# A change to a kernel

A Trainium2 kernel in raw Bass. Each change is traced through the code before it is run; then its result is given, and at the end why.

## The inputs

From the reference program:

~~~python
D_MODEL = 1024
BATCH = 1
SEQ = 256
DEPTH = 4
N_MIXERS = 3
HEAD_DIM = 64
N_HEADS = 12
MIX_WIDTH = N_HEADS * HEAD_DIM
N_MEM = 256
N_MEM_HEADS = 4
MEM_WIDTH = N_MEM_HEADS * HEAD_DIM
ROPE_DIM = HEAD_DIM // 4
ROPE_THETA = 500000.0
POS_OFFSET_RANGE = 8192
IDX_HEADS = 8
IDX_DIM = 64
TOPK_MAX = 256
QBLOCK_A = 64
DIL_PAIRS = ((128, 1), (512, 4), (2048, 16))
B_GROUP_HEADS = 4
B_V_DIM = MIX_WIDTH // B_GROUP_HEADS
MOBA_BLOCK = 256
MOBA_TOPK = 3
QBLOCK_C = 16
D_FF = -(-8 * D_MODEL // (3 * 256)) * 256
ALPHA = (2 * DEPTH) ** 0.25
BETA = (8 * DEPTH) ** -0.25
LN_EPS = 1e-5
WIDTH_A = 3 * MIX_WIDTH + IDX_HEADS * IDX_DIM + IDX_HEADS + IDX_DIM + MEM_WIDTH
WIDTH_BC = 3 * MIX_WIDTH + MEM_WIDTH
DEPTH_2 = 2
PLE_DIM = 256
DA_HEADS = 4
DA_V = 2 * HEAD_DIM
DA_QK = DA_HEADS * 2 * HEAD_DIM
DA_WIDTH = DA_HEADS * DA_V
MLA_HEADS = 8
MLA_NOPE = 64
MLA_ROPE = 32
MLA_V = 64
MLA_Q_RANK = 256
MLA_KV_RANK = 128
MLA_WIDTH = MLA_HEADS * MLA_V
SW_HEADS = 8
SW_KV_HEADS = 2
def setup_inputs(seed=0):
    out = dict(first_inputs(seed))
    for name, value in second_inputs(seed + 1).items():
        if name != "x":
            out[name + "_2"] = value
    return out
def setup_inputs(seed=0):
    import zlib
    import numpy as np
    out = dict(_drawn_inputs(seed))
    spreads = {}
    factors = {'mem_ln_g': 8.0,
     'idx_kn_g': 5.959,
     'idx_kn_b': 6.708,
     'mla_q_norm_2': 5.75,
     'mla_kv_norm_2': 2.772,
     'sw_sinks_2': 5.228}
    for name, (base, spread) in spreads.items():
        noise = np.random.default_rng([zlib.crc32(name.encode()), seed]).standard_normal(out[name].shape)
        drawn = base * np.exp(spread * noise) if base else spread * noise
        out[name] = __import__('jax').numpy.asarray(drawn.astype(out[name].dtype))
    for name, factor in factors.items():
        out[name] = (out[name] * factor).astype(out[name].dtype)
    return out
~~~

## The kernel

This version passes the check below. Parts that the changes do not touch are left out, as marked.

~~~python
import math
from contextlib import ExitStack
import numpy as np
import concourse.bass as bass
from concourse import mybir
F32 = mybir.dt.float32
F32R = mybir.dt.float32r
I32 = mybir.dt.int32
ALU = mybir.AluOpType
ACT = mybir.ActivationFunctionType
AX = mybir.AxisListType
P = 128
T = 2
N = T * P
D = 1024
DEPTH = 4
HD = 64
# ... lines 18 to 20 left out
IDXH = 8
# ... lines 22 to 28 left out
MLA_K = 96
BIAS_HEADS = DA_H + SW_H
REL_BUCKETS = 32
# ... lines 32 to 35 left out
CAUSAL = 384
# ... lines 37 to 49 left out
def t5_bucket_rows():
# ... lines 51 to 53 left out
    half = REL_BUCKETS // 2
# ... lines 55 to 62 left out
def shape_constants():
# ... lines 64 to 66 left out
        both = np.concatenate([keep(q0, k0), keep(q1, k1)], 1)
        return np.where(both, 0.0, NEG).astype(np.float32)
    masks = np.stack([
# ... lines 70 to 87 left out
class Phase:
    def __init__(self, kind, layer=None, chunks=None, t_need=0, batches=None, steps=None, block=None,
                 stage_need=0, bias_need=0, fn=None, n=None, incs=1, act_taken=0, dve_taken=0,
                 act_need=0, src=None, dst=None, low=None, z=None, gain=None, head=None,
                 heads=None, first=0, steps_before=0, index_before=0):
        self.kind = kind
        self.layer = layer
        self.chunks = chunks
        self.t_need = t_need
        self.batches = batches
        self.steps = steps
        self.block = block
        self.stage_need = stage_need
        self.bias_need = bias_need
        self.fn = fn
        self.n = n
        self.incs = incs
        self.act_taken = act_taken
        self.dve_taken = dve_taken
        self.act_need = act_need
        self.src = src
        self.dst = dst
        self.low = low
        self.z = z
        self.gain = gain
        self.head = head
        self.heads = heads
        self.first = first
        self.steps_before = steps_before
        self.index_before = index_before
class Batch:
    def __init__(self, b, moves, dst, split, after, hi=0):
        self.b = b
        self.moves = moves
        self.dst = dst
        self.split = split
        self.after = after
        self.hi = hi
class Chunk:
    def __init__(self, c, index, acts, k_tiles, col, width, how, dst, eng, count, act_taken,
                 dve_taken_before, stage_before, bank, free_when):
        self.c = c
        self.index = index
        self.acts = acts
        self.k_tiles = k_tiles
        self.col = col
        self.width = width
        self.how = how
        self.dst = dst
        self.eng = eng
        self.count = count
        self.act_taken = act_taken
        self.dve_taken_before = dve_taken_before
        self.stage_before = stage_before
        self.bank = bank
        self.free_when = free_when
        self.units = []
        self.last = None
class Unit:
    def __init__(self, u, k0, nk, chunk, weight):
        self.u = u
        self.k0 = k0
        self.nk = nk
        self.chunk = chunk
        self.weight = weight
        self.pre = []
        self.gain = None
# ... lines 155 to 160 stand in the diff
        self.q = q
        self.k = k
        self.v = v
        self.out = out
        self.width = width
        self.dv = dv
        self.scale = scale
        self.flavour = flavour
        self.mask = mask
        self.heads_out = heads_out
        self.pre = pre
        self.v_taken = v_taken
        self.bias_row = bias_row
        self.maps = len(q)
        self.s = 0
        self.i = 0
        self.bank = 0
        self.free_when = []
        self.before = []
        self.fill = []
        self.tb = []
        self.mixed = 0
        self.normal = 0
        self.pool_normal = 0
        self.ahead = []
class Turn:
    def __init__(self, b, j, blocks):
# ... lines 188 to 193 stand in the diff
        self.g = g
        self.b = b
        self.stage = None
class Plan:
    def __init__(self):
        self.phases = []
        self.units = []
        self.chunks = []
        self.n_t = 0
        self.n_hi = 0
        self.n_steps = 0
        self.n_stage = 0
        self.n_taken = {"dve": 0, "act": 0}
        self.n_index = 0
        self.n_mixed = 0
        self.n_normal = 0
        self.n_pool_normal = 0
        self.n_bias = 0
        self.block = 1
        self.k_ready = {"x": [0] * 8, "h": [0] * (FF // P), "s": [0] * 4, "s2": [0] * 4,
                        "mixed": [0] * 8}
        self.out_ready = [0] * 8
        self.bank_held = [None] * 4
        self.pair = 1
        self.fixed_pair = None
    def take_banks(self, bank, n, then):
        waits = []
        for b in range(bank, bank + n):
            if self.bank_held[b] is not None and self.bank_held[b] not in waits:
                waits.append(self.bank_held[b])
            self.bank_held[b] = then
        return waits
    def add(self, kind, **kw):
        ph = Phase(kind, **kw)
        self.phases.append(ph)
        return ph
    def batch(self, source, moves, dst, split, after):
        b = Batch(self.n_t, moves, dst, split, after)
        self.n_t += 1
# ... lines 233 to 236 left out
    def split_batches(self, source, k0, nk, dst, d0, after):
        out = []
        for k in range(0, nk, 4):
            m = min(4, nk - k)
            for t in range(T) if m > 2 else (None,):
# ... lines 242 to 244 left out
                out.append(self.batch(source, moves, (dst, d0 + k, m, P, t), True, when))
            for j in range(m):
                self.k_ready[dst][d0 + k + j] = self.n_t
                if dst == "s" and d0 + k + j >= 2:
                    self.k_ready["s2"][d0 + k + j - 2] = self.n_t
        return out
    def half_batches(self, source, half, dst, after):
        k = 4 * half
        out = [self.batch(source, [(source, t, (k + j) * P, P) for j in range(4)], (dst, k, 4, P, t), True, after[t])
               for t in range(T)]
        self.k_ready[dst][k:k + 4] = [self.n_t] * 4
        return out
    def head_batches(self, source, cols, width, dst, d0, after):
# ... lines 258 to 263 left out
    def open_chunk(self, weight, k_tiles, acts, spec, index, before=None):
        col, width, how, dst = spec
# ... lines 266 to 270 left out
        bank = 2 * self.pair
# ... lines 272 to 286 left out
    def linear(self, weight, k_tiles, acts, chunks, before=None, gains=None):
        ph = self.add("linear", chunks=[])
        for ci, spec in enumerate(chunks):
            ch = self.open_chunk(weight, k_tiles, acts, spec, ci, before)
            ph.chunks.append(ch)
            if ci == 0:
                ch.units[0].gain = gains
        return ph
# ... lines 295 to 300 left out
    def attention(self, steps, layer=None, fill=(), fill_steps=1):
        ph = self.add("attention", t_need=self.n_t, steps=steps, layer=layer, block=self.block, first=self.n_steps,
                      index_before=self.n_index, bias_need=self.n_bias, stage_need=self.n_stage)
# ... lines 304 to 308 left out
        def scores_of(i):
            s = steps[i]
            s.s, s.i = self.n_steps, i
            self.n_steps += 1
            if s.pre is not None:
                s.before = s.pre()
# ... lines 315 to 324 left out
        for i, s in enumerate(steps):
            ahead = 1 if s.maps > 2 or fill and i < fill_steps else 2
            while scored <= min(i + ahead, len(steps) - 1):
                s.ahead.append(scores_of(scored))
                scored += 1
            self.fixed_pair = fill_pair
            while len(s.fill) < per_step and (waiting or opened):
                if not opened:
                    weight, k_tiles, acts, spec = waiting.pop(0)
                    opened += self.open_chunk(weight, k_tiles, acts, spec, 0).units
                s.fill.append(opened.pop(0))
# ... lines 336 to 339 left out
            if self.block == 1:
# ... lines 341 to 345 left out
                for _, tile, _, _ in s.out:
                    self.out_ready[tile] = s.s + 1
            for j in range(1 if s.flavour in ("dilated", "differential") else s.maps):
                s.tb.append(Turn(self.n_t, j, 3 if s.width == CAUSAL else 4))
                self.n_t += 1
        assert not waiting and not opened
        return ph
def plan(w):
# ... lines 354 to 357 left out
    def norm(gain, fn, source, rest="norm_rest", between=None):
# ... lines 359 to 363 left out
        ph = p.stage(rest, gain=gain, incs=2)
        gain.stage = ph.n
        p_gains.append(gain)
        after = norm_src()
# ... lines 368 to 371 left out
        return ("stage", p.n_stage)
    def norm_src():
        return [("stage", p.n_stage - 1), ("stage", p.n_stage)]
    def taken(n=None):
# ... lines 376 to 382 stand in the diff
    p.linear(w["w_mem_kv"][0], 8, "x", [(0, 512, "mem_kv", 0)], second)
    p.add("tables")
    for l in range(1, DEPTH):
        p.linear(w["w_mem_kv"][l], 8, "x", [(0, 512, "mem_kv", l)])
# ... lines 387 to 391 left out
    for l in range(DEPTH):
        kind, j = l % 3, l // 3
        width = 3144 if kind == 0 else 2560
        qm = 2888 if kind == 0 else 2304
        win = (w["w_in_a"], w["w_in_b"], w["w_in_c"])[kind][j]
        src = ("U", width, 0)
        v_a = (2 * MIX, 512)
        load = dict(layer=l, steps_before=p.n_steps)
        if kind == 0:
            lin_copy(win, src, [(2304, 292), (2596, 292)], before=second)
            p.stage("rope_index", src=src, layer=j)
            lin_copy(win, src, [(0, 512)])
            p.add("load_mem_kv", **load)
# ... lines 405 to 414 stand in the diff
            fill = [(win, 8, "x", (2048, 256, "copy", (src, 2048))), (win, 8, "x", (qm, 256, "copy", (src, qm)))]
        else:
            lin_copy(win, src, [(0, 512), (512, 512), (1024, 512)], before=second)
            p.add("load_mem_kv", **load)
            p.stage("rope_heads", src=src)
            lin_copy(win, src, [v_a])
            fill = [(win, 8, "x", (2048, 512, "copy", (src, 2048)))]
            if kind == 1:
                lin_copy(win, src, [(2048, 512)])
# ... lines 424 to 427 left out
        p.transpose(p.head_batches(src, [P * i for i in range(6)], P, "QT", 0, roped)
                    + p.head_batches(src, [MIX + P * i for i in range(6)], P, "KT", 0, roped))
        def memory_tiles(l=l, src=src, qm=qm, v_all=v_all):
            return (p.head_batches(src, [qm, qm + P], P, "QT", 6, ("acc_taken_dve", v_all))
                    + p.head_batches("MKV", [0, P], P, "KT", 6, ("mem_kv_landed", 16 * (l + 1))))
        def pair(i, src, col, tile, **kw):
            return Step(q=[(i, HD * m, HD) for m in range(2)], k=[(i, HD * m, HD) for m in range(2)],
                        v=[(src, col + HD * m, HD, m, 0, HD * m) for m in range(2)], out=[(0, tile, 0, P)], **kw)
        if kind == 1:
            def dilated(b):
                whole, part = 3 * (b // 2) + 2 * (b % 2), 3 * (b // 2) + 1
                at = HD * (b % 2)
                return Step(q=[(2 * g + b // 2, at, HD) for g in range(3)],
                            k=[(2 * g + b // 2, at, HD) for g in range(3)],
                            v=[(src, 2 * MIX + P * whole, P, 0, 0, 0), (src, 2 * MIX + P * part + at, HD, 0, 1, at)],
                            out=[(0, whole, 0, P), (1, part, at, at + HD)], flavour="dilated", v_taken=v_now)
            steps = [dilated(b) for b in range(4)]
        else:
            steps = [pair(i, src, 2 * MIX + P * i, i, mask="selected" if kind == 0 else "causal",
# ... lines 447 to 451 left out
        p.linear(w["w_out"][l], 8, "mixed", [(c, n, "residual", c) for c, n in column_chunks(0, D)], gains=g)
        second = norm(g, "layer_norm", "x")
        chunks, before = [], dict(second)
# ... lines 455 to 461 left out
        for i, (c, n) in enumerate(widths):
            chunks += [(c, n, "silu", ("G",)), (FF + c, n, "up", i)]
            if i:
                before[(2 * i + 1, 0)] = h_batches(i - 1)
        p.linear(w["w_gate_up"][l], 8, "x", chunks, before)
        g = ln_gain("ln2_g", "ln2_b", l)
        k_last = widths[-1][0] // P
        p.linear(w["w_down"][l], FF // P, "h", [(c, n, "residual", c) for c, n in column_chunks(0, D)],
# ... lines 470 to 475 left out
    for l in range(DEPTH_2):
        win = w["w_in_2"][l]
        g = ln_gain("norm_pre_2", None, l)
        p.units[-1].late_gain = g
# ... lines 480 to 482 left out
        def branch(weight, mixed, first, between=()):
# ... lines 484 to 491 left out
        lin_copy(win, da, [(0, 512), (512, 512), (1024, 512)], before=second)
# ... lines 493 to 546 left out
def build(nc, a, out):
# ... lines 548 to 551 left out
    with ExitStack() as ctx:
        def sb(name, shape, dt=F32):
            return ctx.enter_context(nc.sbuf_tensor(name, shape, dt))
        def sem(name):
            return ctx.enter_context(nc.semaphore(name))
# ... lines 557 to 576 left out
        sums = sb("sums", [P, 2, 4])
# ... lines 578 to 580 left out
        with att:
            def sba(name, shape, dt=F32):
                return att.enter_context(nc.sbuf_tensor(name, shape, dt))
            U = sba("U", [P, 7488])
            QT = sba("QT", [P, 8, N])
            KT = sba("KT", [P, 8, N])
            L = sba("L", [P, 2 * 3 * CAUSAL])
# ... lines 588 to 594 left out
        ctx.enter_context(nc.sbuf_tensor("attention_or_ffn", [P, 7488 + 4096 + 6 * CAUSAL + 1024], F32))
        first = ExitStack()
        with first:
            masks = first.enter_context(nc.sbuf_tensor("masks", [P, 4, CAUSAL], F32))
            selected = first.enter_context(nc.sbuf_tensor("selected", [P, CAUSAL], F32))
            scores = first.enter_context(nc.sbuf_tensor("scores", [P, CAUSAL], F32))
# ... lines 601 to 606 left out
        ctx.enter_context(nc.sbuf_tensor("first_or_second", [P, 4 * CAUSAL + 2 * CAUSAL + T * 512 + T * P], F32))
# ... lines 608 to 611 left out
        ops = ctx.enter_context(nc.psum_tensor("ops", [P, 2, 512], F32))
        S = {n: sem(n) for n in (
            "ident_landed", "prologue_landed", "x_landed", "mem_landed", "lambda_terms", "lambda_exp", "angles",
            "trig_done", "rel_ready", "rel_rows_made", "rel_rows_saved", "mem_kv_saved",
            "mem_kv_landed", "bias_landed", "ple_landed", "out_landed", "hi_ready", "lo_ready",
            "unit_used", "acc_taken_dve", "acc_taken_act", "t_ready", "t_hi", "t_taken", "stage",
            "scores_ready", "logits_ready", "max_ready", "probs_ready", "mixed_ready", "pv_ready",
# ... lines 619 to 623 left out
        def rows(src):
            if src == "x":
                return x[:]
            if src == "tmp":
                return tmp[:].rearrange("p (t c) -> p t c", t=T)
            if src == "H":
                return H[:]
            if src == "Y":
                return gain[:, :, 1, :]
            if src == "KI":
                return KI[:].rearrange("p (t c) -> p t c", t=T)
            if src == "MKV":
                return MKV[:].rearrange("p (t c) -> p t c", t=T)
            name, cols, off = src
            buf = {"U": U, "tmp": tmp}[name]
            if name == "tmp":
                off = 0
            return buf[:, off:off + T * cols].rearrange("p (t c) -> p t c", t=T)
# ... lines 642 to 649 left out
        def batch_dst(b, buf):
            _, d0, m, width, t = b.dst
# ... lines 652 to 654 left out
        def batch_src(b):
            _, _, m, width, t = b.dst
# ... lines 657 to 685 left out
        def _(sp):
# ... lines 687 to 697 left out
            sp.dma_start(rows("tmp"), a["mem"][0].rearrange("(t p) d -> p t d", p=P)).then_inc(S["mem_landed"], 16)
# ... lines 699 to 716 left out
        def _(pool):
# ... lines 718 to 738 left out
            for ph in p.phases:
                if ph.kind == "linear":
                    for ch in ph.chunks:
                        for u in ch.units:
                            split_unit(u.u + AHEAD)
                elif ph.kind == "attention":
# ... lines 745 to 750 left out
        def _(act):
            def split_unit(n):
                if n >= len(p.units):
                    return
                u = p.units[n]
# ... lines 756 to 758 left out
                nc.scalar.copy(w_hi[:, n % SPLIT, 0:u.nk, 0:u.chunk.width],
                               raw[:, n % RAW, 0:u.nk, 0:u.chunk.width]).then_inc(S["hi_ready"], 1)
            def batch_hi(b):
                act.wait_ge(S["t_ready"], b.b + 1)
                hi, _, _ = act_split(b.dst[0])
                nc.scalar.copy(batch_dst(b, hi), batch_src(b)).then_inc(S["t_hi"], 1)
# ... lines 765 to 776 left out
            def take_chunk(ch):
                act.wait_ge(S["unit_used"], ch.last + 1)
                act.wait_ge(S["stage"], ch.stage_before)
                if ch.how == "silu":
                    fn = ACT.Silu
                    if ch.dst[0] == "G":
                        dst = G[:, :, 0:ch.width]
                        if ch.index:
                            act.wait_ge(S["acc_taken_dve"], ch.dve_taken_before)
                    else:
                        src, col = ch.dst
                        dst = rows(src)[:, :, col:col + ch.width]
                else:
                    fn = ACT.Sigmoid
                    _, _, col = ch.dst
                    dst = rows("tmp")[:, :, col:col + ch.width]
                    act.wait_ge(S["acc_taken_dve"], ch.dve_taken_before)
                nc.scalar.activation(dst, acc[:, ch.bank:ch.bank + 2, 0:ch.width], fn).then_inc(S["acc_taken_act"], 1)
            def after_unit(u):
# ... lines 796 to 801 stand in the diff
                if s.flavour == "sinks":
                    nc.scalar.activation(sink_exp[:, slot, :], sink_exp[:, slot, :], ACT.Exp)
                for m in range(1 if s.flavour == "dilated" else s.maps):
                    for t in range(T):
                        part = lg[:, :, tile_cols(s, t)] if s.flavour == "dilated" else lg[:, m, tile_cols(s, t)]
# ... lines 807 to 817 left out
            def output_hi(s):
                act.wait_ge(S["pv_ready"], s.s + 1)
                for half, tile, p0, p1 in s.out:
                    hi, _ = act_tile("mixed", tile)
                    ins = nc.scalar.copy(hi[p0:p1], ops[p0:p1, s.s % 2, N * half:N * half + N])
                ins.then_inc(S["out_hi"], 1)
            for ph in p.phases:
                if ph.kind == "linear":
                    for ch in ph.chunks:
# ... lines 827 to 832 stand in the diff
                    nc.scalar.activation(small[:, 0, 4:8], small[:, 0, 0:4], ACT.Exp).then_inc(S["lambda_exp"], 1)
                    act.wait_ge(S["angles"], 1)
                    nc.scalar.activation(trig[:].rearrange("p s t f -> p (s t f)"), L[:, 640:736],
                                         ACT.Sin).then_inc(S["trig_done"], 1)
                    act.wait_ge(S["rel_rows_made"], 1)
                    act.dma_start(rel_rows, L[0:BIAS_HEADS, 1152:1152 + REL_ROW].unsqueeze(1)
                                  .to_broadcast([BIAS_HEADS, P, REL_ROW])).then_inc(S["rel_rows_saved"], 16)
                elif ph.kind == "transpose":
# ... lines 841 to 844 left out
                elif ph.kind == "save_mem_kv":
# ... lines 846 to 848 left out
                elif ph.kind == "load_mem_kv":
                    if ph.layer == 0:
                        act.wait_ge(S["mem_kv_saved"], 16 * DEPTH)
                    else:
                        act.wait_ge(S["pv_ready"], ph.steps_before)
                    act.dma_start(MKV[:], mem_kv[ph.layer]).then_inc(S["mem_kv_landed"], 16)
                elif ph.kind == "load_bias":
                    act.wait_ge(S["logits_ready"], ph.steps_before)
                    act.wait_ge(S["pv_ready"], ph.steps_before)
# ... lines 858 to 861 left out
                    for off, lo, n in ((255, 0, P), (127, P, N)):
                        src = bass.AP(rel_rows.tensor, off + P * REL_ROW * ph.head,
                                      [[REL_ROW - 1, P], [P * REL_ROW, ph.heads], [1, n]])
                        act.dma_start(bias[:, 0:ph.heads, lo:lo + n], src).then_inc(S["bias_landed"], 16)
# ... lines 866 to 881 stand in the diff
                        if s.normal:
                            normalise(s)
                        if s.normal and s.i:
                            output_hi(ph.steps[s.i - 1])
# ... lines 886 to 892 left out
        def _(pe):
            def do_batch(b):
                if b.b >= 2:
                    pe.wait_ge(S["t_taken"], b.b - 1)
                pe.wait_ge(S[b.after[0]], b.after[1])
                for i, (src, t, col, width) in enumerate(b.moves):
# ... lines 899 to 904 stand in the diff
                    for name, count in ch.free_when:
# ... lines 906 to 911 stand in the diff
                    pe.wait_ge(S["t_taken"], u.t_need)
                pe.wait_ge(S["lo_ready"], u.u + 1)
                slot = u.u % SPLIT
                for k in range(u.nk):
# ... lines 916 to 925 left out
            def do_scores(s):
                for b in s.before:
                    do_batch(b)
                if s.before:
                    pe.wait_ge(S["t_taken"], s.before[-1].b + 1)
                for name, count in s.free_when:
                    pe.wait_ge(S[name], count)
                for m in range(s.maps):
                    (qt, base, k), (kt, kbase, _) = s.q[m], s.k[m]
                    for t in range(T):
                        c = tile_cols(s, t)
                        ins = nc.tensor.matmul(acc[:, s.bank + m, c], QT[base:base + k, qt, P * t:P * t + P],
                                               KT[kbase:kbase + k, kt, 0:c.stop - c.start],
                                               start=True, stop=True)
                ins.then_inc(S["scores_ready"], 1)
            def turn(s):
# ... lines 942 to 946 left out
                for tb in s.tb:
# ... lines 948 to 951 left out
                    pe.wait_ge(S["t_taken"], tb.b - 1)
# ... lines 953 to 956 left out
            def do_values(s):
                if s.s >= 2:
                    pe.wait_ge(S["out_taken"], s.s - 1)
                if s.v_taken:
                    pe.wait_ge(S["acc_taken_dve"], s.v_taken)
                if s.normal:
                    pe.wait_ge(S["t_taken"], s.tb[-1].b + 1)
                    for src, col, n, m, half, p0 in s.v:
                        o = ops[p0:p0 + n, s.s % 2, N * half:N * half + N]
                        for kt in range(T):
# ... lines 967 to 971 left out
                            ins = nc.tensor.matmul(o_part, rows(src)[:, kt, col:col + n], blocks,
# ... lines 973 to 975 left out
                for tb, (src, col) in zip(s.tb, s.v):
                    pe.wait_ge(S["t_taken"], tb.b + 1)
                    for t in range(T):
                        o0 = (tb.j * T + t) * s.dv
                        keys = range(T) if s.width == FULL else range(t + 1)
                        for kt in keys:
                            blk = tile_cols(s, t).start + P * kt
                            ins = nc.tensor.matmul(ops[:, s.s % 2, o0:o0 + s.dv], PT[:, tb.j, blk:blk + P],
                                                   rows(src)[:, kt, col:col + s.dv],
# ... lines 985 to 987 left out
            for ph in p.phases:
                if ph.kind == "transpose":
                    for b in ph.batches:
                        do_batch(b)
                elif ph.kind == "linear":
                    for ch in ph.chunks:
                        for u in ch.units:
                            do_unit(u)
                elif ph.kind == "tables":
                    pe.wait_ge(S["prologue_landed"], 16 * len(PRO))
# ... lines 998 to 1018 stand in the diff
                        pe.wait_ge(S["index_relu"], ph.index_before)
                    do_scores(ph.steps[0])
                    for s in ph.steps:
                        for other in s.ahead:
# ... lines 1023 to 1030 left out
        def _(dve):
            v = nc.vector
            chain = [0]
            def link(ins):
                chain[0] += 1
                ins.then_inc(S["dve_chain"], 1)
                dve.wait_ge(S["dve_chain"], chain[0])
            def rsqrt(y, var, n):
# ... lines 1039 to 1042 left out
                for _ in range(3):
# ... lines 1044 to 1061 left out
            def norm_apply(src, dst, g, cols, done=None):
                gg, bb = g
                for t in range(T):
                    ins = v.scalar_tensor_tensor(out=src[:, t, cols], in0=src[:, t, cols],
                                                 scalar=mean_var[:, 2 * t:2 * t + 1], in1=gg[:, cols],
                                                 op0=ALU.subtract, op1=ALU.mult)
                link(ins)
                for t in range(T):
                    ins = v.scalar_tensor_tensor(out=dst[:, t, cols], in0=src[:, t, cols], scalar=rs[:, t:t + 1],
                                                 in1=bb[:, cols], op0=ALU.mult, op1=ALU.add)
# ... lines 1072 to 1075 left out
            def rms_scale(src, width):
                ms = small[:, 1, 0:2]
                for t in range(T):
                    ins = v.tensor_tensor_reduce(out=L[:, t * width:(t + 1) * width], in0=src[:, t, :],
# ... lines 1080 to 1093 left out
            def rms_post(cols, g, done):
                z = rows("tmp")
                rms_apply(z, z, g, cols)
                for t in range(T):
                    v.tensor_tensor(x[:, t, cols], x[:, t, cols], z[:, t, cols], ALU.add).then_inc(done, 1)
# ... lines 1099 to 1110 left out
            def tables():
# ... lines 1112 to 1138 left out
                v.tensor_tensor(L[0:BIAS_HEADS, 1152:1152 + REL_ROW], ops[0:BIAS_HEADS, 0, 0:REL_ROW],
                                L[0:BIAS_HEADS, 1536:1536 + REL_ROW], ALU.add).then_inc(S["rel_rows_made"], 1)
# ... lines 1141 to 1154 left out
            def take_batch(b):
                ps = batch_src(b)
                if b.split:
                    hi, lo, _ = act_split(b.dst[0])
                    dve.wait_ge(S["t_hi"], b.hi)
                    ins = v.tensor_tensor(batch_dst(b, lo), ps, batch_dst(b, hi).bitcast(F32), ALU.subtract)
                else:
                    dve.wait_ge(S["t_ready"], b.b + 1)
                    ins = v.tensor_copy(batch_dst(b, {"QT": QT, "KT": KT}[b.dst[0]]), ps)
                ins.then_inc(S["t_taken"], 1)
            def take_chunk(ch):
# ... lines 1166 to 1168 left out
                if ch.how == "copy":
# ... lines 1170 to 1173 left out
                    ins = v.tensor_copy(rows(src)[:, :, col:col + ch.width], ps)
                elif ch.how == "mem_kv":
                    l = ch.dst
                    ins = v.tensor_copy(rows(("U", 512, 1024 * l)), ps)
                elif ch.how == "residual":
                    c = slice(ch.dst, ch.dst + ch.width)
                    y = rows("tmp")
# ... lines 1181 to 1189 left out
                elif ch.how in ("branch_first", "branch"):
                    dve.wait_ge(S["acc_taken_act"], ch.act_taken)
                    c = slice(ch.dst, ch.dst + ch.width)
                    y, gate = rows("Y")[:, :, c], rows("tmp")[:, :, c]
                    if ch.how == "branch_first":
                        ins = v.tensor_tensor(y, gate, ps, ALU.mult)
                    else:
                        link(v.tensor_tensor(gate, gate, ps, ALU.mult))
# ... lines 1198 to 1225 stand in the diff
                    link(ins)
                    for t, c in ((0, slice(0, P)), (1, slice(P, CAUSAL))):
                        ins = v.match_replace(scores[:, c], best[:, t, :], scores[:, c], SENTINEL)
                    link(ins)
                if rounds[1] < TOPK // 8:
                    v.memset(small[:, 7, 0:1], 0.0).then_inc(done, 1)
                    return
                link(v.tensor_scalar(selected[:], scores[:], SENTINEL, NEG, ALU.not_equal, ALU.mult))
                v.tensor_tensor(selected[:], selected[:], masks[:, 0, :], ALU.add).then_inc(done, 1)
            def do_stage(ph):
# ... lines 1236 to 1239 left out
                if fn == "mem_norm":
                    dve.wait_ge(S["mem_landed"], 16)
                    m = rows("tmp")
# ... lines 1243 to 1249 left out
                elif fn == "layer_norm":
                    dve.wait_ge(S["acc_taken_dve"], ph.dve_taken)
                    norm_scale(D, LN_EPS)
                    norm_now[0] = (rows("tmp"), x[:], gains(ph.gain))
# ... lines 1254 to 1256 left out
                elif fn == "rope_index":
                    dve.wait_ge(S["acc_taken_dve"], ph.dve_taken)
                    r = rows(ph.src)
# ... lines 1260 to 1263 left out
                    norm_scale(HD, LN_EPS)
                    norm_apply(ki, ki, (knorm[:, ph.layer, 0, :], knorm[:, ph.layer, 1, :]), slice(0, HD))
                    rope(ki.unsqueeze(2), 1, 0, 8)
                    twice = rows("KI").rearrange("p t (m d) -> p t m d", m=2)
                    v.tensor_copy(twice, ki.unsqueeze(2).to_broadcast([P, T, 2, HD]))
                    rope(r[:, :, 2304:2816].rearrange("p t (n d) -> p t n d", d=HD), IDXH, 0, 8)
                    wi = r[:, :, 2816:2816 + IDXH]
                    v.tensor_scalar(wi, wi, (IDXH * HD) ** -0.5, None, ALU.mult).then_inc(done, 1)
                elif fn == "rope_heads":
                    dve.wait_ge(S["acc_taken_dve"], ph.dve_taken)
                    rope(rows(ph.src)[:, :, 0:2 * MIX].rearrange("p t (n d) -> p t n d", d=HD), 2 * HEADS, 0, 8)
# ... lines 1275 to 1277 left out
                elif fn == "rms_pre":
# ... lines 1279 to 1281 left out
                    rms_apply(x[:], rows("tmp"), norm_now[0], HALF[0], done)
                elif fn == "rms_pre_rest":
                    rms_apply(x[:], rows("tmp"), norm_now[0], HALF[1], done)
                elif fn == "rms_post":
                    dve.wait_ge(S["acc_taken_dve"], ph.dve_taken)
                    rms_scale(rows("tmp"), D)
# ... lines 1288 to 1298 left out
                elif fn == "sub_norm":
                    dve.wait_ge(S["out_taken"], ph.steps_before)
# ... lines 1301 to 1308 left out
                    heads = o.rearrange("p t (h e) -> p t h e", e=P)
# ... lines 1310 to 1314 left out
                    v.tensor_tensor(o, o, rows(ph.src)[:, :, 1536:2048], ALU.mult).then_inc(done, 1)
                elif fn == "gate_mixed":
                    dve.wait_ge(S["out_taken"], ph.steps_before)
# ... lines 1318 to 1320 left out
                    v.tensor_tensor(o, o, rows(src)[:, :, col:col + 512], ALU.mult).then_inc(done, 1)
# ... lines 1322 to 1330 left out
                elif fn == "latent_rope_q":
                    dve.wait_ge(S["acc_taken_dve"], ph.dve_taken)
                    heads = rows(ph.src).rearrange("p t (n d) -> p t n d", d=MLA_K)
                    rope(heads[:, :, :, HD:MLA_K], MLA_H, 8, 16)
                    v.memset(small[:, 7, 0:1], 0.0).then_inc(done, 1)
                elif fn == "latent_keys":
                    dve.wait_ge(S["t_ready"], ph.t_need)
                    heads = rows(ph.dst).rearrange("p t (n d) -> p t n d", d=MLA_K)
# ... lines 1339 to 1353 left out
            def attention(ph):
# ... lines 1355 to 1398 left out
                def combine(s):
                    lg, slot = step_logits(s), s.s % 2
                    dve.wait_ge(S["probs_ready"], s.s + 1)
                    if s.s >= 2:
                        dve.wait_ge(S["out_taken"], s.s - 1)
# ... lines 1404 to 1426 left out
                def take_turns(s):
                    for tb in s.tb:
                        dve.wait_ge(S["t_ready"], tb.b + 1)
                        v.tensor_copy(PT[:, tb.j, 0:tb.blocks * P],
                                      tps[:, tb.b % 2, 0:tb.blocks * P]).then_inc(S["t_taken"], 1)
                def outputs(s):
                    slot, rc = s.s % 2, recips[:, s.s % 2, :]
                    if s.normal:
                        dve.wait_ge(S["out_hi"], s.normal)
                        for half, tile, p0, p1 in s.out:
                            hi, lo = act_tile("mixed", tile)
                            ins = v.tensor_tensor(lo[p0:p1], ops[p0:p1, slot, N * half:N * half + N],
                                                  hi[p0:p1].bitcast(F32), ALU.subtract)
                        ins.then_inc(S["out_taken"], 1)
                        return
                    dve.wait_ge(S["pv_ready"], s.s + 1)
                    dst = rows(s.heads_out)[:, :, s.out:s.out + (s.dv if s.mixed else P)]
                    if s.flavour == "differential":
                        ins = v.tensor_copy(dst, ops[:, slot, 0:T * P].rearrange("p (t e) -> p t e", t=T))
                    else:
                        o = ops[:, slot, 0:4 * HD].rearrange("p (m t e) -> p m t e", m=2, t=T)
                        r4 = rc.rearrange("p (m t) -> p m t", m=2).unsqueeze(3).to_broadcast([P, 2, T, HD])
                        ins = v.tensor_tensor(dst.rearrange("p t (m e) -> p m t e", m=2), o, r4, ALU.mult)
                    ins.then_inc(S["out_taken"], 1)
                logits(ph.steps[0])
                maxima(ph.steps[0])
                for s in ph.steps:
                    for other in s.ahead:
                        for b in other.before:
# ... lines 1456 to 1467 left out
            for ph in p.phases:
                if ph.kind == "stage":
                    do_stage(ph)
                elif ph.kind == "transpose":
                    for b in ph.batches:
                        take_batch(b)
                elif ph.kind == "linear":
                    for ch in ph.chunks:
# ... lines 1476 to 1487 stand in the diff
def kernel(**inputs):
    import concourse.bacc as bacc
    from concourse.bass_utils import run_bass_kernel_spmd
    nc = bacc.Bacc("TRN2", target_bir_lowering=False, num_devices=1)
    arrays, aps = {}, {}
    given = {k: np.ascontiguousarray(v) for k, v in inputs.items()}
    for name, arr in {**given, **shape_constants()}.items():
        arrays[f"in_{name}"] = arr
        aps[name] = nc.dram_tensor(f"in_{name}", arr.shape, mybir.dt.from_np(arr.dtype), kind="ExternalInput").ap()
    out = nc.dram_tensor("out", (1, N, D), F32, kind="ExternalOutput").ap()
# ... lines 1498 to 1500 left out
~~~

## The check

Each version is built for the chip and then run in the instruction-level simulator with its race detector on. The run must end, and the outputs must be finite and agree with the reference within bounds. A version can fail by a data race, a semaphore race, a deadlock, NaN or inf, wrong values, a read of memory that it has not written, or a refusal by the build. The simulator fills memory that was never written with NaN and refuses most reads of bytes that still belong to an earlier tile.

## Change 1, to the kernel above

~~~diff
--- before.py
+++ after.py
@@ -155,6 +155,7 @@
         self.late_gain = None
         self.t_need = 0
         self.out_need = 0
+        self.index = []
 class Step:
     def __init__(self, q, k, v, out, width=CAUSAL, dv=HD, scale=SCALE, flavour="plain", mask=None,
                  heads_out=None, pre=None, v_taken=0, bias_row=0):
@@ -188,6 +189,14 @@
         self.b = b
         self.j = j
         self.blocks = blocks
+class IndexGroup:
+    def __init__(self, n, t, heads, src, t_need, steps_before):
+        self.n = n
+        self.t = t
+        self.heads = heads
+        self.src = src
+        self.t_need = t_need
+        self.steps_before = steps_before
 class Gain:
     def __init__(self, j, g, b):
         self.j = j
@@ -376,7 +385,7 @@
         return ("acc_taken_dve", p.n_taken["dve"] if n is None else n)
     def lin_copy(win, src, cols, dst0=None, before=None):
         at = cols[0][0] if dst0 is None else dst0
-        p.linear(win, 8, "x", [(c, n, "copy", (src, at + c - cols[0][0])) for c, n in cols], before)
+        return p.linear(win, 8, "x", [(c, n, "copy", (src, at + c - cols[0][0])) for c, n in cols], before)
     g = ln_gain("mem_ln_g", "mem_ln_b", None)
     p.first_gain = g
     second = norm(g, "mem_norm", "tmp")
@@ -405,10 +414,20 @@
             p.transpose(p.head_batches(src, [2304 + P * i for i in range(4)], P, "QT", 0, stage_src())
                         + p.head_batches("KI", [0], P, "KT", 0, stage_src()))
             lin_copy(win, src, [(512, 512)])
-            p.add("index_scores", t_need=p.n_t, src=src, first=p.n_index, steps_before=p.n_steps)
-            p.n_index += 2 * IDXH
+            groups = []
+            for t in range(T):
+                per_bank = 512 // (P * (t + 1))
+                for h in range(0, IDXH, 2 * per_bank):
+                    for half in range(2):
+                        heads = range(h + half, h + 2 * per_bank, 2)
+                        groups.append(IndexGroup(p.n_index, t, heads, src, p.n_t, p.n_steps))
+                        p.n_index += 1
+            index_units = lin_copy(win, src, [(1024, 512)]).chunks[0].units
+            for u in index_units:
+                left = len(index_units) - (u.u - index_units[0].u)
+                for _ in range(-(-len(groups) // left)):
+                    u.index.append(groups.pop(0))
             p.stage("top_k", src=(0, 4))
-            lin_copy(win, src, [(1024, 512)])
             p.stage("rope_heads", src=src)
             p.stage("top_k", src=(4, 8))
             lin_copy(win, src, [v_a])
@@ -796,6 +815,12 @@
                 split_unit(u.u + AHEAD)
                 if u.u == u.chunk.last and u.chunk.eng == "act":
                     take_chunk(u.chunk)
+            def index_relu(g):
+                act.wait_ge(S["index_ready"], g.n + 1)
+                if g.n >= 2:
+                    act.wait_ge(S["index_added"], g.n - 1)
+                nc.scalar.activation(L[:, 512 * (g.n % 2):512 * (g.n % 2) + 512], ops[:, g.n % 2, :],
+                                     ACT.Relu).then_inc(S["index_relu"], 1)
             def exponentials(s):
                 lg, slot = step_logits(s), s.s % 2
                 act.wait_ge(S["max_ready"], s.s + 1)
@@ -827,6 +852,8 @@
                         for u in ch.units:
                             for b in u.pre:
                                 batch_hi(b)
+                            for g in u.index:
+                                index_relu(g)
                             after_unit(u)
                 elif ph.kind == "tables":
                     act.wait_ge(S["lambda_terms"], 1)
@@ -866,16 +893,6 @@
                 elif ph.kind == "load_ple":
                     act.dma_start(rows(("U", 256, 3072)), a["p_2"][ph.layer, 0].rearrange("(t p) d -> p t d", p=P)
                                   ).then_inc(S["ple_landed"], 16)
-                elif ph.kind == "index_scores":
-                    for i in range(2 * IDXH):
-                        n = ph.first + i
-                        t = i // IDXH
-                        act.wait_ge(S["index_ready"], n + 1)
-                        if n >= 2:
-                            act.wait_ge(S["index_added"], n - 1)
-                        w = P * (t + 1)
-                        nc.scalar.activation(L[:, 512 * (n % 2):512 * (n % 2) + w], ops[:, n % 2, 0:w],
-                                             ACT.Relu).then_inc(S["index_relu"], 1)
                 elif ph.kind == "attention":
                     exponentials(ph.steps[0])
                     for s in ph.steps:
@@ -899,6 +916,20 @@
                     ins = nc.tensor.transpose(tps[0:width, b.b % 2, P * i:P * i + P],
                                               rows(src)[:, t, col:col + width], ident[:])
                 ins.then_inc(S["t_ready"], 1)
+            def index_scores(g):
+                pe.wait_ge(S["t_taken"], g.t_need)
+                pe.wait_ge(S["rel_rows_made"], 1)
+                if g.steps_before:
+                    pe.wait_ge(S["out_taken"], g.steps_before)
+                if g.n >= 2:
+                    pe.wait_ge(S["index_relu"], g.n - 1)
+                w = P * (g.t + 1)
+                for i, h in enumerate(g.heads):
+                    base = HD * (h % 2)
+                    ins = nc.tensor.matmul(ops[:, g.n % 2, w * i:w * i + w],
+                                           QT[base:base + HD, h // 2, P * g.t:P * g.t + P],
+                                           KT[base:base + HD, 0, 0:w], start=True, stop=True)
+                ins.then_inc(S["index_ready"], 1)
             def do_unit(u):
                 ch = u.chunk
                 if u.k0 == 0:
@@ -906,6 +937,8 @@
                         pe.wait_ge(S[name], count)
                 for b in u.pre:
                     do_batch(b)
+                for g in u.index:
+                    index_scores(g)
                 if u.out_need:
                     pe.wait_ge(S["out_taken"], u.out_need)
                 else:
@@ -998,21 +1031,6 @@
                     nc.tensor.matmul(ops[0:BIAS_HEADS, 0, 0:REL_ROW], L[0:REL_BUCKETS, 1024:1024 + BIAS_HEADS],
                                      L[0:REL_BUCKETS, 1152:1152 + REL_ROW], start=True, stop=True
                                      ).then_inc(S["rel_ready"], 1)
-                elif ph.kind == "index_scores":
-                    pe.wait_ge(S["t_taken"], ph.t_need)
-                    pe.wait_ge(S["rel_rows_made"], 1)
-                    if ph.steps_before:
-                        pe.wait_ge(S["out_taken"], ph.steps_before)
-                    for i in range(2 * IDXH):
-                        n = ph.first + i
-                        t, h = i // IDXH, i % IDXH
-                        base = HD * (h % 2)
-                        if n >= 2:
-                            pe.wait_ge(S["index_relu"], n - 1)
-                        w = P * (t + 1)
-                        nc.tensor.matmul(ops[:, n % 2, 0:w], QT[base:base + HD, h // 2, P * t:P * t + P],
-                                         KT[base:base + HD, 0, 0:w], start=True, stop=True
-                                         ).then_inc(S["index_ready"], 1)
                 elif ph.kind == "attention":
                     pe.wait_ge(S["t_taken"], ph.t_need)
                     if ph.index_before:
@@ -1198,28 +1216,28 @@
                         ins = v.tensor_tensor(y, y, gate, ALU.add)
                 ins.then_inc(S["acc_taken_dve"], 1)
             norm_now = [None]
-            index_done = [0]
             saved = [False]
-            def index_scores(ph):
-                wi = rows(ph.src)[:, :, 2816:2816 + IDXH]
-                for i in range(2 * IDXH):
-                    t, h = i // IDXH, i % IDXH
-                    n = index_done[0]
-                    w = P * (t + 1)
-                    dst = scores[:, 0:P] if t == 0 else scores[:, P:CAUSAL]
-                    relu = L[:, 512 * (n % 2):512 * (n % 2) + w]
-                    dve.wait_ge(S["index_relu"], n + 1)
+            def index_add(g):
+                wi = rows(g.src)[:, :, 2816:2816 + IDXH]
+                w = P * (g.t + 1)
+                dst = scores[:, 0:P] if g.t == 0 else scores[:, P:CAUSAL]
+                dve.wait_ge(S["index_relu"], g.n + 1)
+                for i, h in enumerate(g.heads):
+                    at = 512 * (g.n % 2) + w * i
+                    relu, weight = L[:, at:at + w], wi[:, g.t, h:h + 1]
                     if h == 0:
-                        ins = v.tensor_scalar(dst, relu, wi[:, t, 0:1], None, ALU.mult)
+                        ins = v.tensor_scalar(dst, relu, weight, None, ALU.mult)
                     else:
-                        ins = v.scalar_tensor_tensor(out=dst, in0=relu, scalar=wi[:, t, h:h + 1], in1=dst,
+                        ins = v.scalar_tensor_tensor(out=dst, in0=relu, scalar=weight, in1=dst,
                                                      op0=ALU.mult, op1=ALU.add)
-                    ins.then_inc(S["index_added"], 1)
-                    index_done[0] += 1
-                    dve.wait_ge(S["index_added"], index_done[0])
-                link(v.tensor_tensor(scores[:], scores[:], masks[:, 0, :], ALU.add))
+                    if h != g.heads[-1]:
+                        link(ins)
+                ins.then_inc(S["index_added"], 1)
+                dve.wait_ge(S["index_added"], g.n + 1)
             def top_k(rounds, done):
                 best = small[:, 4:6, 0:8]
+                if rounds[0] == 0:
+                    link(v.tensor_tensor(scores[:], scores[:], masks[:, 0, :], ALU.add))
                 for _ in range(*rounds):
                     for t, c in ((0, slice(0, P)), (1, slice(P, CAUSAL))):
                         ins = v.max(best[:, t, :], scores[:, c])
@@ -1476,12 +1494,12 @@
                         for u in ch.units:
                             for b in u.pre:
                                 take_batch(b)
+                            for g in u.index:
+                                index_add(g)
                         if ch.eng == "dve":
                             take_chunk(ch)
                 elif ph.kind == "tables":
                     tables()
-                elif ph.kind == "index_scores":
-                    index_scores(ph)
                 elif ph.kind == "attention":
                     attention(ph)
 _CONSTS = ("c_ident", "c_masks", "c_inv", "c_onehot", "c_relmask")
~~~

### Trace

1. The hunks, in the diff's order.
 - `Unit` gains `self.index = []`.
 - New `IndexGroup` holds n, t, heads, src, t_need and steps_before.
 - `lin_copy` returns the phase from `p.linear`.
 - `plan`: the `index_scores` phase becomes groups hung on the units of the (1024, 512) linear. `top_k` (0,4) moves after that linear. `n_index` counts groups.
 - ACT: `index_relu(g)` copies a whole `ops` bank to 512 columns of L. It runs per unit before `after_unit`, and the phase branch goes.
 - PE: `index_scores(g)` puts several heads in one `ops` bank with one `index_ready` increment. It runs in `do_unit`, and the phase branch goes.
 - DVE: `index_add(g)` increments `index_added` once per group, and the mask add moves into `top_k`.
 - DVE loop: calls `index_add` per unit, and its old branch goes.

2. Groups by hand. For t=0, `per_bank` = 512/128 = 4, and `range(0, 8, 8)` gives h=0: heads 0,2,4,6 (n=0) and 1,3,5,7 (n=1). For t=1, `per_bank` = 2 and h is 0 or 4: 0,2 (n=2), 1,3 (n=3), 4,6 (n=4), 5,7 (n=5). All 8 heads occur once per t. Widths are 4·128 and 2·256, so each group fills 512 columns exactly. Layer 3, the other kind 0 layer, gets n=6..11.

3. Distribution. `linear` ends in `return ph`, so `.chunks[0].units` exists. The unit count is set in lines left out, so several are tried. Two units: ceil(6/2)=3, then 3. Four: 2, 2, 1, 1. Eight: six ones, then zero. At the last unit `left` is 1 and takes all that remains, given consecutive `u.u`. No pop from an empty list occurs, since the range is fixed before popping and never exceeds the length. Every `Unit` has the list, so fill units in attention iterate over nothing.

4. PE writes. `ops[:, g.n % 2, w * i:w * i + w]`: n=0 writes 0..511 of bank 0; n=5 writes 0:256 and 256:512 of bank 1. Could two row tiles meet in one bank? `base = HD * (h % 2)`: the heads of a group share parity, so a bank gets one row tile per group. Even n means base 0 and bank 0, odd n means base 64 and bank 1, in layer 3 as well (n=6 is even). Linear units write `acc`, a different tensor.

5. Does `start=True` on head 2 harm head 0's columns? The Trainium skill's PSUM page says the first-matmul flag clears the bits of the whole bank but not its data. Nothing accumulates in these groups, so data written earlier in the bank stays. Each matmul overwrites its own columns, and the union is the full bank that ACT reads.

6. Reuse of `ops`. For n=2 PE waits `index_relu` >= 1, meaning n=0 has been read. For n=5 it waits 4, meaning n=3. For n=6 it waits 5, and also `out_taken` >= `steps_before`. In the normal output path DVE waits `out_hi` before its `out_taken` increment, so the ACT and DVE reads of attention outputs are both over. The tables matmul in bank 0 is covered by `rel_rows_made`. Attention still waits `index_before`, now 6 or 12, equal to the new number of ACT increments. The removed PE branch's waits on `t_taken`, `rel_rows_made` and `out_taken` all reappear.

7. One increment for several matmuls: the TensorE page says matmuls start and complete in program order, so the increment on the last covers the group. ACT waits `g.n + 1`, which matches one increment per group.

8. L. ACT writes 0:512 or 512:1024, where before only up to 256 columns of each half were used. Is anything live in 256:512 or 768:1024? The rel-bias operands begin at 1024 and the rel row at 1152, outside the range. The angles at 640:736 were consumed earlier by ACT's own Sin, and `trig_done` follows it. Rope scratch in L belongs to DVE in the `rope_index` stage; the transposes wait for that stage and PE waits `t_taken`, so `index_ready` comes after. In layer 3, L may overlay FFN buffers or old logits; the PE work and DVE takes that used those precede this layer's x and the `out_taken` wait.

9. L reuse in the loop: n=2 waits `index_added` >= 1, n=5 waits 4, n=6 waits 5. In `index_add` every head but the last is linked, and the last increments `index_added`. All reads of the half are therefore finished when the count moves.

10. DVE sums. Group 0 begins with h=0 and initialises `scores[:, 0:P]`; group 2 begins with h=0 and initialises `scores[:, P:CAUSAL]`. Is the later read-modify-write ordered? Between heads `link` waits, and between groups `dve.wait_ge(S["index_added"], g.n + 1)` waits. Offsets `w * i` match PE's packing: head 6 of t=0 is i=3, columns 384:512; head 7 of t=1 is i=1, columns 256:512. Widths 128 and 256 agree with dst. The weights `wi` were written in the `rope_index` stage, and the stage, transpose, relu chain orders that write before this read.

11. The mask add. `top_k` with src (0,4) has `rounds[0] == 0` and adds once through `link`; (4,8) does not repeat it. All six groups precede it on DVE, and the last group's wait proves completion. The call in `do_stage` is left out, but `range(*rounds)` shows the pair form. `rope_heads` follows, by which time ACT's L writes are consumed.

12. Could the engines lock? For the four-unit case: PE u0 issues n=0,1 without needing this layer's relus. ACT does relu 0,1 before `after_unit(u0)`. PE u1 needs relus 1 and 2, which are these. ACT at u1 needs `index_added` 1 and 2; DVE reaches n=0,1 after the preceding chunk, whose matmuls PE already issued. In the two-unit case n=2 sits in u0 and needs only relu 0, earlier in the same ACT list. Weight splits for unit u come from an `after_unit` earlier by AHEAD, so no group waits on its own unit's split. If `split_unit(u+AHEAD)` needs unit u used, that unit's groups have already been served by ACT. AHEAD and SPLIT values are not printed, but no new cycle appears for a look-ahead within the slots.

13. QT and KT. Groups read QT tiles 0..3 and KT tile 0. The next writer is DVE for the roped heads, after its index waits and after later transposes on PE. `g.t_need` is `p.n_t` after the KI transpose, so all operands have landed. The intermediate linear adds no batches.

14. Operand rules: fp32 64-row matmuls with 128 or 256 moving columns, an ACT read of one 2 KiB PSUM bank, and DVE inputs both from SBUF at partition 0. All are legal forms.

15. Weighing: no fault was found. The riskiest new access is the full 512-column reuse of L and `ops` across six alternating groups; `act.wait_ge(S["index_added"], g.n - 1)` and `pe.wait_ge(S["index_relu"], g.n - 1)` close it. The remaining doubt lies in lines left out (unit sizes, AHEAD, rope scratch). The forecast is a pass.

Verdict before the run: it passes the check (chance of passing: 88 in 100).

### Result

The version passed the check.

## Why change 1 passed

A near version failed with a data race:

~~~text
PsumBankConflict: PSUM bank conflict (core 0): PE WRITE(ops) and the earlier PE WRITE(ops) both use PSUM bank 6, partitions 0-31, and nothing orders them: the earlier instruction is PE instruction #428 and engine PE is only synchronized with PE instructions through #379. PSUM collision: two Tensor Engine matmuls from different row tiles (stationary operands at SBUF partitions 0 and 64, tiling mode 64x128) write the same PSUM bank quadrant (partitions 0-127 and 0-127) without ordering. The PE array runs different row tiles of one tiling mode concurrently; on trn2 this is NRT error 1004 (PSUM_COLLISION) at 4 or more fp32 columns per matmul and silently wrong sums at 1-2 columns.
[cut]
~~~

From that version to this one:

~~~diff
--- before.py
+++ after.py
@@ -418,7 +418,9 @@
             for t in range(T):
                 per_bank = 512 // (P * (t + 1))
-                for h in range(0, IDXH, per_bank):
-                    groups.append(IndexGroup(p.n_index, t, range(h, h + per_bank), src, p.n_t, p.n_steps))
-                    p.n_index += 1
+                for h in range(0, IDXH, 2 * per_bank):
+                    for half in range(2):
+                        heads = range(h + half, h + 2 * per_bank, 2)
+                        groups.append(IndexGroup(p.n_index, t, heads, src, p.n_t, p.n_steps))
+                        p.n_index += 1
             index_units = lin_copy(win, src, [(1024, 512)]).chunks[0].units
             for u in index_units:
~~~

The fragile point is which heads share a PSUM bank. In `index_scores`, `base = HD * (h % 2)` puts even heads in the row tile at partition 0 and odd heads in the one at 64, with no wait between a group's matmuls into `ops[:, g.n % 2, ...]`.

The Trainium skill's PSUM page gives the deciding rule: different row tiles may not write one bank at the same time, and software must order them. The message agrees with it.

The near version grouped `range(h, h + per_bank)`: heads 0,1,2,3 at t=0, or pairs such as 0,1 at t=1. Its message names two PE writes of `ops` from partitions 0 and 64 in one bank. Likely two neighbouring heads of one group; the message does not name heads.

Here `heads = range(h + half, h + 2 * per_bank, 2)` keeps one parity per group. All even n hold even heads in bank 0, and all odd n odd heads in bank 1. Reuse of a bank by a later group waits for `pe.wait_ge(S["index_relu"], g.n - 1)`. Concurrent row tiles therefore land in different banks.

In the kernel before the change each bank took one head per turn, and the wait on `index_relu` at `n - 1` separated turns.

The trace in hindsight. The forecast was right. Step 4 decided it: it asked whether two row tiles meet in a bank and closed the question with the parity of the heads, including layer 3, where n starts at 6. Recounting the six groups, the 4·128 and 2·256 columns, the unit splits and the wait values gives the same numbers. Step 8 on overlays and rope scratch in L, and step 12 on AHEAD and SPLIT, rested on left-out lines. The pass shows that neither stopped this simulated run; behaviour on a chip is not run.

To carry over. When several matmuls are packed into one PSUM bank with no wait between them, check the start partition of each stationary operand: writes from different row tiles of one tiling mode into the same quadrant of the bank need an order or separate banks.
